# A change to a kernel

A Trainium2 kernel in raw Bass. Each change is traced through the code before it is run; then its result is given, and at the end why.

## The inputs

From the reference program:

~~~python
D_MODEL = 1024
BATCH = 1
SEQ = 256
DEPTH = 1
DA_GROUPS = ((128, 1), (512, 4), (2048, 16))
DA_HEADS = 4
DA_HEAD_DIM = 128
DA_WIDTH = DA_HEADS * DA_HEAD_DIM
DA_BLOCK = 128
GLA_HEADS = 4
GLA_KEY_DIM = D_MODEL // 2
GLA_VALUE_DIM = D_MODEL
GLA_DK = GLA_KEY_DIM // GLA_HEADS
GLA_DV = GLA_VALUE_DIM // GLA_HEADS
GLA_GATE_RANK = 16
GLA_GATE_NORMALIZER = 16.0
GLA_CHUNK = 64
N_EXPERTS = 32
TOP_K = 4
D_FF = D_MODEL
SWIGLU_ALPHA = 1.702
SWIGLU_LIMIT = 7.0
MOE_BLOCK = 128
RMS_EPS = 1e-5
NEG_INF = -1e30
IN_SPLITS = (3 * len(DA_GROUPS) * DA_WIDTH, GLA_KEY_DIM, GLA_KEY_DIM, GLA_VALUE_DIM,
             GLA_VALUE_DIM, GLA_GATE_RANK, 2 * D_MODEL)
IN_WIDTH = sum(IN_SPLITS)
IN_OFFSETS = tuple(sum(IN_SPLITS[:i + 1]) for i in range(len(IN_SPLITS) - 1))
kernel_name = "hybrid_dilated_gla_moe_block"
_drawn_inputs = setup_inputs
def setup_inputs(seed: int = 0) -> dict:
    key = jax.random.key(seed)
    ks = jax.random.split(key, 17)
    f32 = jnp.float32
    def nrm(k, shape, fan_in):
        return jax.random.normal(k, shape, f32) * (fan_in ** -0.5)
    def gain(k, shape):
        return 1.0 + 0.02 * jax.random.normal(k, shape, f32)
    def small(k, shape, scale):
        return scale * jax.random.normal(k, shape, f32)
    return {
        'x': jax.random.normal(ks[0], (BATCH, SEQ, D_MODEL), f32),
        'ln1_w': gain(ks[1], (DEPTH, D_MODEL)),
        'w_in': nrm(ks[2], (DEPTH, D_MODEL, IN_WIDTH), D_MODEL),
        'w_gk2': nrm(ks[3], (DEPTH, GLA_GATE_RANK, GLA_KEY_DIM), GLA_GATE_RANK),
        'b_gk2': small(ks[4], (DEPTH, GLA_KEY_DIM), 0.1),
        'gla_norm_w': gain(ks[5], (DEPTH, GLA_DV)),
        'w_proj_a': nrm(ks[6], (DEPTH, DA_WIDTH, D_MODEL), DA_WIDTH),
        'w_proj_b': nrm(ks[7], (DEPTH, GLA_VALUE_DIM, D_MODEL), GLA_VALUE_DIM),
        'w_out': nrm(ks[8], (DEPTH, D_MODEL, D_MODEL), D_MODEL),
        'ln2_w': gain(ks[9], (DEPTH, D_MODEL)),
        'w_router': nrm(ks[10], (DEPTH, D_MODEL, N_EXPERTS), D_MODEL),
        'b_router': small(ks[11], (DEPTH, N_EXPERTS), 0.01),
        'w_up': nrm(ks[12], (DEPTH, N_EXPERTS, D_MODEL, 2 * D_FF), D_MODEL),
        'b_up': small(ks[13], (DEPTH, N_EXPERTS, 2 * D_FF), 0.02),
        'w_down': nrm(ks[14], (DEPTH, N_EXPERTS, D_FF, D_MODEL), D_FF),
        'b_down': small(ks[15], (DEPTH, N_EXPERTS, D_MODEL), 0.02),
        'lnf_w': gain(ks[16], (D_MODEL,)),
    }
def setup_inputs(seed=0):
    import zlib
    import numpy as np
    out = dict(_drawn_inputs(seed))
    spreads = {}
    factors = {'b_up': 5.306, 'b_down': 6.133, 'lnf_w': 2.859}
    for name, (base, spread) in spreads.items():
        noise = np.random.default_rng([zlib.crc32(name.encode()), seed]).standard_normal(out[name].shape)
        drawn = base * np.exp(spread * noise) if base else spread * noise
        out[name] = __import__('jax').numpy.asarray(drawn.astype(out[name].dtype))
    for name, factor in factors.items():
        out[name] = (out[name] * factor).astype(out[name].dtype)
    return out
~~~

## The kernel

This version passes the check below. Parts that the changes do not touch are left out, as marked.

~~~python
from contextlib import ExitStack
import concourse.bass as bass
from concourse import mybir
ALU = mybir.AluOpType
ACT = mybir.ActivationFunctionType
AX_X = mybir.AxisListType.X
F32 = mybir.dt.float32
F32R = mybir.dt.float32r
BF16 = mybir.dt.bfloat16
I32 = mybir.dt.int32
P = 128
D = 1024
SEQ = 256
TT = SEQ // P
KT = D // P
GROUPS = ((128, 1), (512, 4), (2048, 16))
NG = len(GROUPS)
NH = 4
DK = 128
DV = 256
CH = 64
NCH = SEQ // CH
RANK = 16
GLR_PARTS = 4
E = 32
TOPK = 4
CAP = 64
# ... lines 28 to 34 left out
QKV_CHUNKS = 3 * NG
C_GQ, C_GK, C_GV, C_GOG, C_MERGE, C_PA, C_PB, C_WO, DENSE = 9, 10, 11, 13, 15, 19, 20, 22, 24
UNITS = 2 * DENSE
PROJ_UNITS = 2 * C_PA
U_PA, U_PB, U_WO = 2 * C_PA, 2 * C_PB, 2 * C_WO
# ... lines 40 to 42 left out
HP = P // 2
# ... lines 44 to 48 left out
SPLITS = 3
# ... lines 50 to 63 left out
S_GLR, S_Z, S_GL, S_GLA, S_OBT = 15, 25, 29, 30, 35
def layer(nc, x, ln1_w, w_in, w_gk2, b_gk2, gla_norm_w, w_proj_a, w_proj_b, w_out,
          ln2_w, w_router, b_router, w_up, b_up, w_down, b_down, lnf_w, out):
    ctx = ExitStack()
    with ctx:
        def sb(name, shape, dt=F32):
            return ctx.enter_context(nc.sbuf_tensor(name, shape, dt))
        def sem(name):
            return ctx.enter_context(nc.semaphore(name))
# ... lines 73 to 78 left out
        h_sb = sb("h_sb", [P, TT, D])
        xnT = sb("xnT", [P, KT, SEQ])
# ... lines 81 to 119 left out
        gk2_head = [arena[32 * h:32 * h + RANK, T0 + 3328:T0 + 3328 + DK] for h in range(NH)]
# ... lines 121 to 130 left out
        sel_g = at(M0 + 1920, 2 * TT * CAP).rearrange("p (t s) -> p t s", t=TT)
# ... lines 132 to 135 left out
        sel0 = sel_g[:, :, 0:CAP]
        selT = moe_r("selT", [P, 2, SEQ], 2 * SEQ)
# ... lines 138 to 141 left out
        gates = at(M0 + 1344, TT * NEXT).rearrange("p (t n) -> p t n", t=TT)
        selT_f = at(M0 + 1664, SEQ)
        shared = sb("shared", [P, 1088])
        masks = shared[:, 0:ROW_COLS // 2].bitcast(BF16)
        gla_w = shared[:, 576:576 + DV]
# ... lines 147 to 152 stand in the diff
        slot_no = sb("slot_no", [P, P])
        pick = sb("pick", [P, NEXT])
        vec_r = sb("vec_r", [KT + NH, P])
        vecT = sb("vecT", [P, 2 * KT + NH])
# ... lines 157 to 162 stand in the diff
        epsc = sb("epsc", [P, 1])
        ssq = sb("ssq", [P, 2])
        ssq4 = sb("ssq4", [P, TT, 3])
        warm = sb("warm", [P, 2])
        slot_no1 = sb("slot_no1", [P, CAP])
# ... lines 168 to 190 left out
        sel = sb("sel", [P, TT, CAP], BF16)
        g_slot = sb("g_slot", [P, 2])
        pickL = sb("pickL", [P, UNROLL, CAP], BF16)
        ones64 = sb("ones64", [P, CAP])
        banks = ctx.enter_context(nc.psum_tensor("ps", [P, 8, 512], F32))
        ps = [banks[:, i, :] for i in range(8)]
        slot_loaded = [sem(f"slot_loaded{i}") for i in range(RING)]
        chunk_in = [sem(f"chunk_in{i}") for i in range(PLACES)]
        chunk_used, half_used = sem("chunk_used"), sem("half_used")
        early_in = [sem(f"early_in{i}") for i in range(6)]
        ln2P_in, second_half_in = sem("ln2P_in"), sem("second_half_in")
        x_in = [sem(f"x_in{t}") for t in range(TT)]
        last_part_in, last_half_in, ln1_in, ln1_ps, xs_ok = (
            sem(n) for n in ("last_part_in", "last_half_in", "ln1_in", "ln1_ps", "xs_ok"))
        part_in = [sem(f"part_in{c}") for c in range(DENSE_RING + 3)] + [second_half_in]
        vec_in, glr_in, bias_in, router_in, glaw_in, lnf_in = (
            sem(n) for n in ("vec_in", "glr_in", "bias_in", "router_in", "glaw_in", "lnf_in"))
        ident_ok, dist_ok, const_ok, mask_ok = (sem(n) for n in ("ident_ok", "dist_ok", "const_ok", "mask_ok"))
        vecT_ps, vecT_ok = sem("vecT_ps"), sem("vecT_ok")
        early_ok, ssq_ok, sq1_ok, root_ok, rstd_ok, diag_ok, xT_ps = (
            sem(n) for n in ("early_ok", "ssq_ok", "sq1_ok", "root_ok", "rstd_ok", "diag_ok", "xT_ps"))
        w_part_ok = sem("w_part_ok")
        w_high_ok, w_low_ok, x_high_ok, x_low_ok = (
            sem(n) for n in ("w_high_ok", "w_low_ok", "x_high_ok", "x_low_ok"))
        proj_done, proj_out, tile_done = sem("proj_done"), sem("proj_out"), sem("tile_done")
        added = sem("added")
        oa_high_ok, oa_low_ok, ob_low_ok, mixed_low_ok = (
# ... lines 218 to 225 stand in the diff
            sem(n) for n in ("sig_ok", "o_ssq", "o_root", "o_norm", "obT_ps", "obT_ok"))
        h2_ok, h2_ssq, h2_root, h2_rstd, xs2_ok, x2T_ps, x2T_ok = (
            sem(n) for n in ("h2_ok", "h2_ssq", "h2_root", "h2_rstd", "xs2_ok",
                             "x2T_ps", "x2T_ok"))
        hi_ok, mid_ok = sem("hi_ok"), sem("mid_ok")
        low_ok = [sem(f"low_ok{t}") for t in range(TT)]
        res_ok = [sem(f"res_ok{t}") for t in range(TT)]
        wo_half, part_ok, sel0_ok, xin_half_ps, xin_half_ok = (
            sem(n) for n in ("wo_half", "part_ok", "sel0_ok", "xin_half_ps", "xin_half_ok"))
        lg_ps, lg_shift, lg_exp, taken_ok, count_ps, turns_ok = (
            sem(n) for n in ("lg_ps", "lg_shift", "lg_exp", "taken_ok", "count_ps", "turns_ok"))
        resets_ok, ssq4_ok = sem("resets_ok"), sem("ssq4_ok")
        sel_g_ok = sem("sel_g_ok")
        sel_ok, pick_ok, xin_ps, xin_ok, selT_ps, selT_out, selT_ok = (
            sem(n) for n in ("sel_ok", "pick_ok", "xin_ps", "xin_ok", "selT_ps", "selT_out", "selT_ok"))
        glu_ok, sig_done, act_ok, actT_ps, actT_ok = (
            sem(n) for n in ("glu_ok", "sig_done", "act_ok", "actT_ps", "actT_ok"))
        y_out, y_ok = sem("y_out"), sem("y_ok")
        last_root, stored = sem("last_root"), sem("stored")
        a_tile, mix_ok, mixT_ps, mix_high_ok = (sem(n) for n in ("a_tile", "mix_ok", "mixT_ps", "mix_high_ok"))
        last_rstd, out_ok = sem("last_rstd"), sem("out_ok")
        sum_ps, last_sq, scaled_ok, normed_ok = (
            sem(n) for n in ("sum_ps", "last_sq", "scaled_ok", "normed_ok"))
        SUM_BANK = (6, 7, 4, 5)
        dve_step, dve_turn, act_step = (sem(n) for n in ("dve_step", "dve_turn", "act_step"))
# ... lines 251 to 337 left out
        def glr_part(g):
            return glrT[0:RANK, :] if g == 0 else xnT[0:RANK, 2 + g, :]
        @block.sync
        def _(sp):
            for t in range(TT):
                sp.dma_start(h_sb[:, t, :], x[0, t * P:t * P + P, :]).then_inc(x_in[t], 16)
            def small_loads():
                sp.dma_start(vec_r[0:KT, :], ln2_w[0].rearrange("(k p) -> k p", p=P)).then_inc(vec_in, 16)
                sp.dma_start(vec_r[KT:KT + NH, :], b_gk2[0].rearrange("(k p) -> k p", p=P)).then_inc(vec_in, 16)
                sp.dma_start(glr_w[:, :, :],
                             w_in[0].rearrange("(k p) n -> p k n", p=P)[:, :, GLR_COL:GLR_COL + RANK]).then_inc(glr_in, 16)
                for h in range(NH):
                    sp.dma_start(gk2_head[h], w_gk2[0][:, h * DK:h * DK + DK]).then_inc(glr_in, 16)
                sp.dma_start(router_w[:, :, :], w_router[0].rearrange("(k p) n -> p k n", p=P)).then_inc(router_in, 16)
# ... lines 352 to 357 left out
            for c in range(DENSE):
                if c == DENSE_RING:
                    sp.dma_start(bias_f[:, 0:2 * D], b_up[0]).then_inc(bias_in, 16)
                    sp.dma_start(bias_f[:, 2 * D:3 * D], b_down[0]).then_inc(bias_in, 16)
# ... lines 362 to 393 left out
            for n in range(SPLITS):
# ... lines 395 to 398 left out
                sp.wait_ge(proj_done, UNITS - SPLITS + n + 1)
# ... lines 400 to 489 left out
            sp.dma_start(lnf, lnf_w.rearrange("(a n) -> a n", a=1).broadcast_to([P, D])).then_inc(lnf_in, 16)
# ... lines 491 to 496 left out
        def _(pool):
            pool.memset(ident[:, :], 0.0).then_inc(ident_ok, 1)
            pool.wait_ge(ident_ok, 1)
            pool.affine_select(out=ident[:, :], in_=ident[:, :], compare_op=ALU.not_equal, fill=1.0, base=0,
                               pattern=[[-1, P]], channel_multiplier=1).then_inc(ident_ok, 1)
            pool.iota(dist[:, 0:P], [[-1, P]], base=0, channel_multiplier=2).then_inc(dist_ok, 1)
            pool.iota(dist[:, P:384], [[-1, SEQ]], base=P, channel_multiplier=2).then_inc(dist_ok, 1)
            pool.iota(dist[:, 384:448], [[-2, HP]], base=0, channel_multiplier=2).then_inc(dist_ok, 1)
            pool.iota(dist[:, 448:576], [[-2, P]], base=P, channel_multiplier=2).then_inc(dist_ok, 1)
            pool.iota(pick_i, [[-1, NEXT]], base=2 * NEXT, channel_multiplier=1).then_inc(dist_ok, 1)
            pool.iota(slot_no[:, :], [[0, 2], [1, CAP]], base=0, channel_multiplier=0,
# ... lines 508 to 519 left out
            pool.iota(slot_no1[:, :], [[1, CAP]], base=1, channel_multiplier=0,
                      allow_small_or_imprecise_dtypes=True).then_inc(const_ok, 1)
            pool.wait_ge(const_ok, 9)
            for g in range(NG - 1):
                pool.memset(probT_far[HP:P, g, :, 0, :], 0.0).then_inc(mask_ok, 1)
            pool.wait_ge(dist_ok, 5)
            pool.tensor_scalar(dist[HP:P, 0:384], dist[HP:P, 0:384], 1 - P, None, ALU.add).then_inc(mask_ok, 1)
            pool.tensor_scalar(dist[HP:P, 384:576], dist[HP:P, 384:576], -P, None, ALU.add).then_inc(mask_ok, 1)
            pool.wait_ge(mask_ok, 4)
            centred = dmod[:, 0:384]
            pool.tensor_scalar(centred, dist[:, 0:384], -HP, None, ALU.add).then_inc(mask_ok, 1)
            pool.wait_ge(mask_ok, 5)
            pool.tensor_tensor(centred, centred, centred, ALU.mult).then_inc(mask_ok, 1)
            pool.wait_ge(mask_ok, 6)
            for cols, d in zip(NEAR_COLS, (slice(0, P), slice(P, 384))):
                pool.tensor_scalar(masks[:, cols], dmod[:, d], float(HP * HP), NEG, ALU.is_gt, ALU.mult).then_inc(mask_ok, 1)
            pool.wait_ge(dist_ok, 4 + NG)
            for g in range(1, NG):
# ... lines 538 to 551 stand in the diff
        def _(act):
            act.dma_start(ln1_r, ln1_w[0].rearrange("(k p) -> k p", p=P)).then_inc(ln1_in, 16)
            act.wait_ge(early_ok, 2)
            act.activation(warm[:, 0:1], epsc[:, 0:1], ACT.Sqrt)
            for t in range(TT):
                act.wait_ge(x_in[t], 16)
                act.activation(xs[:, t, SQ_COLS[t]:D], h_sb[:, t, SQ_COLS[t]:D], ACT.Square,
# ... lines 559 to 561 left out
                act.activation(rstd[:, t:t + 1], ssq[:, t:t + 1], ACT.Sqrt, bias=ssq4[:, t, 0:1], scale=1.0 / D)\
                   .then_inc(root_ok, 1)
            def w_high(u):
                c = u // 2
                if c < DENSE_RING:
                    act.wait_ge(slot_loaded[c] if u % 2 else part_in[c], 16)
                elif u % 2 == 0:
                    act.wait_ge(slot_loaded[c % DENSE_RING], 16 * (c // DENSE_RING + 1))
                if u >= SPLITS:
                    act.wait_ge(proj_done, u - SPLITS + 1)
                act.activation(split_w(u, 0), half_chunk(u), ACT.Copy).then_inc(w_high_ok, 1)
            act.wait_ge(part_in[0], 16)
            act.activation(split_w(0, 0)[:, 0:2, :], half_chunk(0)[:, 0:2, :], ACT.Copy).then_inc(w_part_ok, 1)
            act.wait_ge(lnf_in, 16)
            act.activation(split_w(0, 0)[:, 2:4, :], half_chunk(0)[:, 2:4, :], ACT.Copy).then_inc(w_high_ok, 1)
            act.wait_ge(rstd_ok, 2)
            for t in range(TT):
                act.activation(xs[:, t, 512:D], h_sb[:, t, 512:D], ACT.Copy, scale=rstd[:, t:t + 1]).then_inc(xs_ok, 1)
            act.wait_ge(x_high_ok, 2)
            for k in range(4, KT):
                act.wait_ge(xT_ps, k // 2 + 1)
                act.activation(x_split[:, 0, k, :], ps[2 + k // 2][:, k % 2 * SEQ:k % 2 * SEQ + SEQ], ACT.Copy,
# ... lines 584 to 586 left out
            def projection_out(u):
                c, s = u // 2, u % 2
                if c in NATURAL:
                    if s == 0:
                        return
                    for t in range(TT):
# ... lines 593 to 605 left out
                        act.activation(dst, ps[t][:, :], ACT.Copy).then_inc(proj_out, 1)
                    return
                if c == 0:
                    if s == 0:
                        return
                    for b in range(2):
# ... lines 612 to 615 left out
                        act.activation(qkT[:, c, 0, 2 * b:2 * b + 2, :], ps[b][:, :].rearrange("p (h t) -> p h t", h=2),
                                       ACT.Copy).then_inc(proj_out, 1)
# ... lines 618 to 629 left out
            def probT_out(h):
                act.wait_ge(at_pT_ps, h + 1)
                act.activation(probT_near, ps[6][:, 0:3 * P], ACT.Copy).then_inc(at_pT, 1)
                for g in range(NG - 1):
                    act.activation(probT_far[0:HP, g, :, 0, :],
                                   ps[6][g * HP:g * HP + HP, 3 * P:4 * P].rearrange("p (c j) -> p c j", c=2), ACT.Copy)\
                       .then_inc(at_pT, 1)
                act.activation(probT_far[:, :, :, 1, :], ps[7][:, 0:SEQ].rearrange("p (g c j) -> p g c j", g=NG - 1, c=2),
                               ACT.Copy).then_inc(at_pT, 1)
            def gate_log():
                act.wait_ge(gl_abs, 1)
                act.activation(t2, t2, ACT.Exp, scale=-1.0).then_inc(act_step, 1)
                act.wait_ge(act_step, 1)
                act.activation(t2, t2, ACT.Ln, bias=1.0).then_inc(gl_log, 1)
            def gate_exp():
                act.wait_ge(gl_cum, 1)
                act.activation(t2, t3, ACT.Exp, scale=1.0 / 16.0).then_inc(gl_e, 1)
                act.activation(t4, t3, ACT.Exp, scale=-1.0 / 16.0).then_inc(gl_e, 1)
                act.wait_ge(gl_diff, 1)
                act.activation(t1, t1, ACT.Exp, scale=1.0 / 16.0).then_inc(gl_e, 1)
            def cross_out():
                act.wait_ge(cross_ps, 1)
                act.activation(crossT, ps[6][:, :].rearrange("p (h t) -> p h t", h=NH), ACT.Copy).then_inc(cross_ok, 1)
            def o_evac(t):
# ... lines 654 to 656 left out
                for half in range(2):
                    act.activation(g_o[:, t, half * 512:half * 512 + 512], ps[O_BANK[t][half]][:, :], ACT.Copy)\
                       .then_inc(o_out, 1)
            for u in range(UNITS):
                if u < PROJ_UNITS:
                    projection_out(u)
# ... lines 663 to 670 stand in the diff
                if u >= S_ATT and u < S_ATT + 2 * NH:
                    h, odd = (u - S_ATT) // 2, (u - S_ATT) % 2
                    if odd:
                        probT_out(h)
                        if h + 1 < NH:
                            softmax_exp(h + 1)
# ... lines 677 to 689 stand in the diff
                    cross_out()
                if u == S_GLA:
                    act.wait_ge(proj_out, act_outs(2 * C_MERGE))
                    act.activation(g_o[:, :, :], gog[:, :, :], ACT.Sigmoid).then_inc(sig_ok, 1)
                if u == S_GLA + 1:
# ... lines 695 to 700 left out
                if u == S_OBT:
                    act.wait_ge(oa_low_ok, 1)
                    for j, bank in enumerate((3, 4, 5, 2)):
                        act.wait_ge(obT_ps, j + 1)
                        act.activation(ob_high[:, 2 * j:2 * j + 2, :],
                                       ps[bank][:, :].rearrange("p (k t) -> p k t", k=2), ACT.Copy).then_inc(obT_ok, 1)
                if u == S_OBT - 1:
                    act.wait_ge(o_norm, TT * NH)
                    act.activation(oa_split[:, 0, :, :], oaT[:, :, :], ACT.Copy).then_inc(oa_high_ok, 1)
            act.activation(warm[:, 0:1], epsc[:, 0:1], ACT.Sqrt)
            def squares(n):
                t, first, cols = SHARE[n]
# ... lines 713 to 720 stand in the diff
            squares(4)
            act.wait_ge(ssq4_ok, 5)
            act.wait_ge(part_ok, 1)
            act.activation(rstd[:, 1:2], ssq4[:, 1, 2:3], ACT.Sqrt, bias=ssq[:, 1:2], scale=1.0 / D).then_inc(h2_root, 1)
            for t in range(TT):
                act.wait_ge(h2_rstd, t + 1)
                act.activation(xs2[:, t, :].rearrange("q (c s p) -> q c s p", c=2, s=4),
                               h_sb[:, t, :].rearrange("q (c p s) -> q c s p", c=2, s=4), ACT.Copy,
                               scale=rstd[:, t:t + 1]).then_inc(xs2_ok, 1)
                act.wait_ge(xs2_ok, t + 1)
                act.activation(xs2p[:, 0, t, :], xs2[:, t, :], ACT.Copy).then_inc(hi_ok, 1)
# ... lines 732 to 734 left out
            for t in range(TT):
                act.wait_ge(res_ok[t], 1)
                act.activation(xs2p[:, 1, t, :], xs2[:, t, :], ACT.Copy).then_inc(mid_ok, 1)
            act.wait_ge(turns_ok, 1)
            last_turn = act.value_load(turns_i[0:1, 0:1], min_val=TURNS - 1, max_val=TURNS * MAX_ROUNDS - 1)
            def one_hot_out(n1, par, bank=0):
                act.wait_ge(selT_ps, n1)
                act.wait_ge(selT_ok, n1)
                act.activation(selT_f[:, :], ps[bank][:, 0:SEQ], ACT.Copy, accum_out=g_slot[:, par:par + 1])\
# ... lines 744 to 747 left out
            def expert_act(i, u):
# ... lines 749 to 751 left out
                act.activation(actT, ps[2][:, :], ACT.Copy).then_inc(actT_ok, 1)
# ... lines 753 to 767 left out
            act.activation(actT, ps[2][:, :], ACT.Copy).then_inc(actT_ok, 1)
# ... lines 769 to 771 left out
            act.activation(act_last, ps[2][:, :], ACT.Copy).then_inc(actT_ok, 1)
# ... lines 773 to 776 left out
            act.activation(y_split[:, 0, :], ps[3][:, :], ACT.Copy, scale=g_slot[:, 0:1]).then_inc(y_out, 1)
            act.wait_ge(chunk_used, last_turn * TURN_CHUNKS + down_end(UNROLL - 1, True))
            act.wait_ge(selT_out, n_last(4))
            act.activation(y_last[:, 0, :], ps[1][:, :], ACT.Copy, scale=g_slot[:, 1:2]).then_inc(y_out, 1)
# ... lines 781 to 794 left out
            act.activation(h_sb[:, 1, 512:D], h_sb[:, 1, 512:D], ACT.Copy, scale=rstd[:, 1:2]).then_inc(normed_ok, 1)
            act.wait_ge(normed_ok, 1)
            act.dma_start(out[0].rearrange("(t p) c -> p t c", p=P)[:, 1, 512:D], h_sb[:, 1, 512:D]).then_inc(stored, 16)
            act.wait_ge(stored, 16 * 4)
        @block.vector
        def _(dve):
            steps = [0]
# ... lines 802 to 804 left out
            def then(ins):
                steps[0] += 1
                ins.then_inc(dve_step, 1)
                dve.wait_ge(dve_step, steps[0])
            dve.memset(ones[:, :], 1.0).then_inc(early_ok, 1)
            dve.memset(epsc[:, :], EPS).then_inc(early_ok, 1)
            def x_inverse(t):
# ... lines 812 to 814 left out
                dve.tensor_scalar(diag[:, t, :], ident[:, :], rstd[:, t:t + 1], None, ALU.mult).then_inc(diag_ok, 1)
            def x_squares(t):
                dve.wait_ge(x_in[t], 16)
                dve.tensor_tensor_reduce(xs[:, t, 0:SQ_COLS[t]], h_sb[:, t, 0:SQ_COLS[t]], h_sb[:, t, 0:SQ_COLS[t]],
                                         1.0 / D, EPS, ALU.mult, ALU.add, ssq4[:, t, 0:1]).then_inc(ssq_ok, 1)
            x_squares(0)
            dve.wait_ge(ident_ok, 2)
# ... lines 822 to 873 left out
            def share_T(n):
                t, first, cols = SHARE[n]
                at_col = 256 if n == 4 else 0
                return t, first // P, cols // P, ps[B_BANK[min(n, 3)]][:, at_col:at_col + cols]
            def router_side(n):
                t, k, tiles, bank = share_T(n)
                dve.wait_ge(x2T_ps, n + 1)
                dve.tensor_tensor(xnT[:, k:k + tiles, t * P:t * P + P], bank.rearrange("p (k t) -> p k t", k=tiles),
                                  ln2T[:, k:k + tiles].unsqueeze(2).broadcast_to([P, tiles, P]), ALU.mult)\
                   .then_inc(x2T_ok, 1)
            def residual(n):
                t, first, cols = SHARE[n]
                if t == 0:
                    dve.wait_ge(tile_done, tiles_done(C_WO + n // 2))
                elif n == 3:
                    dve.wait_ge(wo_half, 1)
                else:
                    dve.wait_ge(proj_done, U_WO + 2 if n == 1 else UNITS)
                part = h_sb[:, t, first:first + cols]
                dve.tensor_tensor(part, ps[WO_BANK[n]][:, 0:cols], part, ALU.add)\
                   .then_inc(h2_ok, 1)
            def top_four(t):
                dve.wait_ge(lg_ps, t + 1)
# ... lines 897 to 902 stand in the diff
                                              op0=ALU.is_equal, op1=ALU.mult))
                step(dve.tensor_scalar(taken[:, t, :], logit(t), fourth, -1.0, ALU.is_ge, ALU.add))
                dve.wait_ge(dve_step, steps[0] - 1)
                step(dve.tensor_tensor_scan(n_tied[:, t, :], ones64[:, 0:8 + E], tied[:, t, :], 0.0, ALU.mult, ALU.add))
# ... lines 907 to 912 stand in the diff
                then(dve.tensor_tensor(chosen[:, t:t + 1], taken[:, t, 0:1], rstd[:, t:t + 1], ALU.mult))
            def first_slots(t):
                dve.wait_ge(count_ps, t + 1)
                dve.tensor_scalar(sel0[:, t, :], slot_no1[:, :], ps[3][:, t * E:t * E + 1], chosen[:, t:t + 1],
                                  ALU.is_equal, ALU.mult).then_inc(sel0_ok, 1)
# ... lines 918 to 926 left out
            def largest(h):
# ... lines 928 to 930 left out
                for t, cols in enumerate(TILE_COLS):
                    then(dve.tensor_tensor_reduce(prob[:, cols], ps[3 + t][:, 0:cols.stop - cols.start], masks[:, cols],
                                                  scale, -3.0e38, ALU.add, ALU.max, a_max[:, t:t + 1]))
# ... lines 934 to 939 left out
            def attention_out(h):
                dve.wait_ge(at_o_ps, h + 1)
                dve.tensor_copy(oaT[:, h, :].rearrange("p (t j c) -> p t j c", t=TT, c=2),
                                ps[2][:, 0:SEQ].rearrange("p (t c j) -> p t j c", t=TT, c=2)).then_inc(at_o, 1)
            def mix_low(j):
                for t in range(TT):
                    dve.wait_ge(mix_high_ok, TT * j + t + 1)
                    part = (slice(4 * j, 4 * j + 4), slice(t * P, t * P + P))
# ... lines 948 to 951 left out
            def gate_logits():
                dve.wait_ge(z_ps, 1)
# ... lines 954 to 956 left out
                dve.scalar_tensor_tensor(out=t2, in0=t1, scalar=-1.0, in1=t1, op0=ALU.mult, op1=ALU.max)\
                   .then_inc(gl_abs, 1)
            def gate_sums():
                dve.wait_ge(gl_log, 1)
                then(dve.scalar_tensor_tensor(out=t1, in0=t1, scalar=0.0, in1=t2, op0=ALU.min, op1=ALU.subtract))
                dve.wait_ge(resets_ok, 2)
                dve.tensor_tensor_scan(t3, resets, t1, 0.0, ALU.mult, ALU.add).then_inc(gl_cum, 1)
                dve.wait_ge(gl_cum, 1)
                cum = t3.rearrange("p (a c) -> p a c", c=CH)
                dve.tensor_tensor(t1.rearrange("p (a c) -> p a c", c=CH),
                                  cum[:, :, CH - 1:CH].broadcast_to([P, NH * NCH, CH]), cum, ALU.subtract)\
                   .then_inc(gl_diff, 1)
            def gate_products():
                dve.wait_ge(gl_e, 2)
# ... lines 971 to 976 left out
                dve.wait_ge(gl_e, 3)
                then(dve.tensor_tensor(gkT, gkT, t1, ALU.mult))
                for i, (edge, src) in enumerate(((k_edge, gkT), (q_edge, gqT))):
                    dve.tensor_tensor(edge.rearrange("p h (c s) -> p h c s", c=2),
                                      src.rearrange("p (h c s) -> p h c s", h=NH, c=NCH)[:, :, 2 * i:2 * i + 2, :],
                                      decay[:, i, :, :].unsqueeze(3).broadcast_to([P, NH, 2, CH]), ALU.mult)\
                       .then_inc(gl_ops, 1)
            def halves_added(u):
                c, s = u // 2, u % 2
                if c == 1:
                    if s:
                        for m in range(4):
# ... lines 989 to 992 left out
                            dve.tensor_reduce(qkT[:, 1, 0, m, :], ps[2 + m].rearrange("p (i t) -> p t i", i=2),
                                              AX_X, ALU.add).then_inc(added, 1)
                    return
                for m in range(2):
# ... lines 997 to 1006 left out
                    dve.tensor_reduce(dst, ps[m].rearrange("p (i t) -> p t i", i=2), AX_X, ALU.add).then_inc(added, 1)
            for u in range(UNITS):
                if by_weights(u):
                    halves_added(u)
                if U_PB <= u < U_WO and (u - U_PB) % 2:
                    j = (u - U_PB) // 2
                    for t in range(TT):
                        part = merge[:, 1, j, t, :]
# ... lines 1015 to 1019 left out
                        dve.tensor_tensor(part, merge[:, 0, j, t, :], part, ALU.add).then_inc(mix_ok, 1)
# ... lines 1021 to 1064 left out
                if u == S_GLA + 2:
                    dve.wait_ge(o_out, 4)
                    for t in range(TT):
                        for h in range(NH):
                            o = g_o[:, t, h * DV:h * DV + DV]
                            n = NH * t + h
                            squares = at(TMP0 + 2048 + n * DV, DV)
# ... lines 1072 to 1074 left out
                    dve.wait_ge(dve_step, steps[0])
                    dve.sem_inc(o_ssq, 1)
# ... lines 1077 to 1096 left out
                if U_PA <= u < U_PB:
                    dve.wait_ge(proj_out, act_outs(PROJ_UNITS))
                    for t in range(TT):
# ... lines 1100 to 1103 left out
                        part = merge[:, 0, u - U_PA, t, :]
                        then(dve.tensor_tensor(part, part, ps[A_BANK[2 * (u - U_PA) + t]][:, :], ALU.mult))
# ... lines 1106 to 1108 left out
            def gathered(par):
                dve.tensor_tensor(xin[:, par, :, :], ps[2][:, :].rearrange("p (k s) -> p k s", k=KT),
                                  ln2P[:, :].unsqueeze(2).broadcast_to([P, KT, CAP]), ALU.mult).then_inc(xin_ok, 1)
# ... lines 1112 to 1116 left out
            residual(0)
            residual(1)
            router_side(0)
            router_side(1)
            residual(2)
            router_side(2)
            dve.wait_ge(ssq4_ok, 3)
            dve.tensor_reduce(ssq[:, 0:1], ssq4[:, 0, 0:2], AX_X, ALU.add).then_inc(h2_ssq, 1)
            residual(3)
            inverse_root(0)
            router_side(3)
            dve.wait_ge(router_in, 32)
            dve.wait_ge(ssq4_ok, 4)
# ... lines 1130 to 1138 stand in the diff
            dve.tensor_tensor(gate[:, :, :], ranked[:, :, 8:8 + E], ranked[:, :, 0:1].broadcast_to([P, TT, E]),
                              ALU.subtract)\
               .then_inc(lg_shift, 1)
            then(dve.tensor_scalar(slots[:, :, 0:E], place1[:, :, :], -1.0, None, ALU.add))
            def choose_slots(n):
                for t in range(TT):
                    dve.tensor_scalar(sel[:, t, :], slot_no[:, 0:CAP], slots[:, t, bass.ds(n, 1)], None,
# ... lines 1146 to 1155 left out
            for half, ready in enumerate((xin_half_ps, xin_ps)):
                tiles, count = slice(half * 2, 2 + half * 6), 2 + half * 4
                dve.wait_ge(ready, 1)
                dve.tensor_tensor(xin[:, 0, tiles, :],
                                  ps[(4, 2)[half]][:, 0:count * CAP].rearrange("p (k s) -> p k s", k=count),
                                  ln2P0[:, tiles].unsqueeze(2).broadcast_to([P, count, CAP]), ALU.mult)\
# ... lines 1162 to 1184 left out
            dve.sem_inc(turns_ok, 1)
# ... lines 1186 to 1245 left out
            for q in (2, 3):
                cols = slice((q % 2) * 512, (q % 2) * 512 + 512)
                dve.wait_ge(sum_ps, q + 1)
                dve.tensor_tensor(h_sb[:, 1, cols], ps[SUM_BANK[q]][:, :], lnf[:, cols], ALU.mult).then_inc(scaled_ok, 1)
# ... lines 1250 to 1256 left out
            dve.tensor_scalar(h_sb[:, 1, 0:512], h_sb[:, 1, 0:512], rstd[:, 1:2], None, ALU.mult).then_inc(out_ok, 1)
        @block.tensor
        def _(pe):
            def mm(dst, lhsT, rhs, start, stop):
                return pe.matmul(dst, lhsT, rhs, start=start, stop=stop, skip_group_check=True)
# ... lines 1262 to 1266 left out
            pe.wait_ge(ident_ok, 2)
            pe.wait_ge(ln1_in, 16)
            pe.transpose(ps[6][:, 0:KT], ln1_r, ident[0:KT, 0:KT]).then_inc(ln1_ps, 1)
# ... lines 1270 to 1327 left out
            def projection(u):
# ... lines 1329 to 1342 left out
                if c in NATURAL:
                    first = u % 2 == 0
                    tokens = [slice(t, SEQ, 2) if c < QKV_CHUNKS and c > 2 else slice(t * P, t * P + P) for t in range(TT)]
# ... lines 1346 to 1356 left out
                for m in range(2):
                    bank_free(u, m)
                    for k in range(KT):
                        w = [split_w(u, i)[:, k, m * P:m * P + P] for i in range(2)]
                        mm(ps[m], w[0], x_both[:, k, :, :].rearrange("p i t -> p (i t)"), k == 0, False)
                        ins = mm(ps[m][:, 0:SEQ], w[1], x_split[:, 0, k, :], False, k == KT - 1)
# ... lines 1363 to 1388 left out
                ins.then_inc(proj_done, 1)
            def mix_transposed(j):
                pe.wait_ge(mix_ok, TT * j + TT)
                for t in range(TT):
                    for k in range(4):
# ... lines 1394 to 1412 stand in the diff
                    for g in range(NG):
                        cols = FAR_COLS[t][g - 1] if g else NEAR_COLS[t]
                        cols = slice(cols.start - TILE_COLS[t].start, cols.stop - TILE_COLS[t].start)
                        for c in range(2):
                            keys = qkT[:, 1, g, h, c:(t + 1) * P:2] if g else qkT[:, 1, g, h, 0:(t + 1) * P]
                            ins = mm(ps[3 + t][c * HP:c * HP + HP, cols], qkT[:, 0, g, h, t * P + c:t * P + P:2], keys,
                                     True, True)
                ins.then_inc(at_score, 1)
            def at_transposes(h):
                pe.wait_ge(at_prob, 2 * (h + 1))
                blocks = [NEAR_COLS[0], slice(256, 384), slice(384, 512), slice(128, 256), *FAR_COLS[1]]
                for n, cols in enumerate(blocks):
                    ins = pe.transpose(ps[6 + n // 4][:, n % 4 * P:n % 4 * P + P], prob[:, cols], ident[:, :])
                ins.then_inc(at_pT_ps, 1)
            def at_values(h):
# ... lines 1428 to 1433 left out
                cols = slice(h * DK, h * DK + DK)
                mm(ps[2][:, 0:SEQ], v_at[:, 0, 0, cols], probT_near[:, 0:SEQ], True, False)
                mm(ps[2][:, P:SEQ], v_at[:, 0, 1, cols], probT_near[:, SEQ:3 * P], False, False)
                out_T = ps[2][:, 0:SEQ].rearrange("p (t c j) -> p c t j", t=TT, c=2)
                for g in range(1, NG):
                    for c in range(2):
                        ins = mm(out_T[:, c, :, :], v_at[:, g, c, cols], probT_far[:, g - 1, c, :, :], False,
# ... lines 1441 to 1456 left out
            def gla_within(t, done):
                for h in range(NH):
                    ins = mm(o_bank(t, h), attT[:, NH * t + h, :], gv[:, t, h * DV:h * DV + DV], h % 2 == 0, done)
                return ins
            def gla_across():
                for h in range(NH):
                    ins = mm(o_bank(1, h), crossT[:, h, :], gv[:, 0, h * DV:h * DV + DV], False, True)
                ins.then_inc(o_ps, 1)
            first_projection()
            for u in range(PROJ_UNITS):
# ... lines 1467 to 1470 left out
                if u == 3:
                    pe.wait_ge(vec_in, 32)
                    nv = KT + NH
                    pe.transpose(ps[6][:, 0:nv], vec_r[:, :], ident[0:nv, 0:nv]).then_inc(vecT_ps, 1)
# ... lines 1475 to 1484 left out
                if u == S_GLR:
                    pe.wait_ge(glr_in, 16 + 16 * NH)
                    for k in range(0, KT, GLR_PARTS):
                        for i in (1, 0):
                            for g in range(GLR_PARTS):
                                last = k + GLR_PARTS == KT and i == 0
# ... lines 1491 to 1499 stand in the diff
                    ins.then_inc(z_ps, 1)
                if u == S_GL:
                    pe.wait_ge(gl_ops, 2)
                    for t in range(TT):
# ... lines 1504 to 1513 left out
                if u == S_OBT:
                    pe.wait_ge(o_norm, TT * NH)
                    for j, bank in enumerate((3, 4, 5, 2)):
                        for n in range(4):
                            k, t = 2 * j + n // 2, n % 2
                            ins = pe.transpose(ps[bank][:, n * P:n * P + P], g_o[:, t, k * P:k * P + P], ident[:, :])
                        ins.then_inc(obT_ps, 1)
            def h_transposed(n):
                pe.wait_ge(h2_ok, n + 1)
                t, first, cols = SHARE[n]
                at_col = 256 if n == 4 else 0
                for m in range(cols // P):
# ... lines 1526 to 1537 stand in the diff
                if u == U_PB + 2:
                    mix_transposed(0)
            def half_bank(bank, half):
                return ps[bank][half * CAP:half * CAP + CAP, :]
            def bias(bank, n, first):
                for half in range(2):
                    mm(half_bank(bank, half), pickL[:, n, :],
# ... lines 1545 to 1547 left out
            def up_bias(m):
                for bank, first in ((0, 0), (1, D)):
                    for half in range(2):
                        mm(half_bank(bank, half), pickL[:, m % UNROLL, :], hidden_half(bias_p[:, first:first + D], half),
                           True, False)
            def keep_warm(count):
                for _ in range(count):
                    mm(ps[0][:, :], ones[:, :], bias_p[:, 0:512], True, True)
            def first_gather(t, tiles):
# ... lines 1557 to 1564 stand in the diff
                if (u - U_WO) % 2:
                    ins.then_inc(tile_done, 1)
                if u == U_WO:
                    mix_transposed(1)
                if u < U_WO + 2:
                    mixers_out(u, 1).then_inc(proj_done, 1)
            mixers_out(UNITS - 2, 1, 0, 256)
            pe.wait_ge(h2_ok, 2)
            mixers_out(UNITS - 2, 1, 256, 256).then_inc(proj_done, 1)
            h_transposed(0)
# ... lines 1575 to 1591 stand in the diff
            first_gather(0, range(0, 6))
            pe.wait_ge(pick_ok, 2)
            bias(FIRST_BANK[0], 0, 0)
            bias(FIRST_BANK[1], 0, D)
            pe.wait_ge(taken_ok, 2)
            mm(ps[3][:, E:2 * E], upto[:, :], taken_b[:, 1, :], True, False)
            mm(ps[3][:, E:2 * E], ones[:, :], taken_b[:, 0, :], False, True).then_inc(count_ps, 1)
# ... lines 1599 to 1602 left out
            def gather():
                for k in range(KT):
                    for n in range(PIECES * TT):
                        ins = mm(ps[2][:, k * CAP:k * CAP + CAP], xs2p[:, n // TT, n % TT, k * P:k * P + P],
                                 sel[:, n % TT, :], n == 0, n == PIECES * TT - 1)
                ins.then_inc(xin_ps, 1)
            def one_hot_transposed(n_gated, bank=0):
                pe.wait_ge(sel_g_ok, n_gated)
                for t in range(TT):
                    ins = pe.transpose(ps[bank][:, t * P:t * P + P], sel_g[:, t, :], ident[:, :])
                ins.then_inc(selT_ps, 1)
            def scatter(par, t, piece, first=False):
                for half in range(2):
                    rows = slice(half * CAP, half * CAP + CAP)
                    mm(ps[SUM_BANK[2 * t + half]][:, :], selT[rows, par, t * P:t * P + P], y_split[rows, piece, :],
# ... lines 1618 to 1825 left out
~~~

## The check

Each version is built for the chip and then run in the instruction-level simulator with its race detector on. The run must end, and the outputs must be finite and agree with the reference within bounds. A version can fail by a data race, a semaphore race, a deadlock, NaN or inf, wrong values, a read of memory that it has not written, or a refusal by the build. The simulator fills memory that was never written with NaN and refuses most reads of bytes that still belong to an earlier tile. The race detector takes semaphore waits and drains, with what follows from them, as order. Queue order serves between TensorE's matmuls and transposes, except in the row-tile case below; on another engine it does not order a compute instruction's write after an earlier compute instruction's read, whatever the distance. It also counts as data races, when nothing orders them, two engines on one PSUM bank and 32-partition quadrant, reads included; two matmuls from different row tiles of one tiling mode into one bank and quadrant; and two Pool instructions in which different Q7 cores both read or both write the same 16 partitions, the cores being counted from each operand's start partition. A wait on an engine's compute instruction covers its earlier compute instructions. Most reads of SBUF or PSUM bytes last written under another tensor's name are refused, padding included.

## Change 1, to the kernel above

~~~diff
--- before.py
+++ after.py
@@ -147,6 +147,7 @@
         causal = shared[:, 832:832 + P].bitcast(I32)
         glr_w = shared[:, 960:960 + P].rearrange("p (k r) -> p k r", k=KT)
         lnf = shared[:, 0:D]
+        fold = shared[:, D:D + E]
         ident = sb("ident", [P, P])
         upto = sb("upto", [P, P], BF16)
         ones = sb("ones", [P, P], BF16)
@@ -157,6 +158,7 @@
         ln2P = sb("ln2P", [P, KT])
         ln2P0 = sb("ln2P0", [P, KT])
         glrT = sb("glrT", [P, SEQ])
+        lg_part = glrT[:, :]
         router_w = sb("router_w", [P, KT, E])
         router_b = sb("router_b", [P, E])
         bias_p = sb("bias_p", [P, 3 * D], BF16)
@@ -218,8 +220,9 @@
             sem(n) for n in ("oa_high_ok", "oa_low_ok", "ob_low_ok", "mixed_low_ok"))
         at_score, at_max, at_exp, at_prob, at_pT_ps, at_pT, at_o_ps, at_o = (
             sem(n) for n in ("at_score", "at_max", "at_exp", "at_prob", "at_pT_ps", "at_pT", "at_o_ps", "at_o"))
-        glr_ps, glr_ok, z_ps, gl_abs, gl_log, gl_cum, gl_e, gl_diff, gl_ops = (
-            sem(n) for n in ("glr_ps", "glr_ok", "z_ps", "gl_abs", "gl_log", "gl_cum", "gl_e", "gl_diff", "gl_ops"))
+        lg_read = sem("lg_read")
+        groups_ps, groups_ok, z_ps, gl_abs, gl_log, gl_cum, gl_e, gl_diff, gl_ops = (
+            sem(n) for n in ("groups_ps", "groups_ok", "z_ps", "gl_abs", "gl_log", "gl_cum", "gl_e", "gl_diff", "gl_ops"))
         att_zero, att_ps, cross_ps, att_ok, cross_ok, o_ps, o_out = (
             sem(n) for n in ("att_zero", "att_ps", "cross_ps", "att_ok", "cross_ok", "o_ps", "o_out"))
         sig_ok, o_ssq, o_root, o_norm, obT_ps, obT_ok = (
@@ -538,14 +541,18 @@
                 for t, d in enumerate((slice(0, HP), slice(HP, 192))):
                     pool.tensor_scalar(masks[:, FAR_COLS[t][g - 1]], left_over[g - 1][:, d], 0.0, NEG, ALU.is_gt, ALU.mult)                        .then_inc(mask_ok, 1)
             for g in range(1, GLR_PARTS):
-                pool.wait_ge(glr_ok, GLR_PARTS + g - 1)
-                pool.tensor_tensor(glr_part(0), glr_part(0), glr_part(g), ALU.add).then_inc(glr_ok, 1)
+                pool.wait_ge(groups_ok, GLR_PARTS + g - 1)
+                pool.tensor_tensor(glr_part(0), glr_part(0), glr_part(g), ALU.add).then_inc(groups_ok, 1)
             pool.wait_ge(at_o, NH)
             pool.memset(resets, 1.0).then_inc(resets_ok, 1)
             pool.wait_ge(resets_ok, 1)
             pool.memset(resets.rearrange("p (a c) -> p a c", c=CH)[:, :, 0:1], 0.0).then_inc(resets_ok, 1)
             pool.wait_ge(z_ps, 1)
             pool.memset(attT[:, :, :], 0.0).then_inc(att_zero, 1)
+            pool.tensor_tensor(fold, ident[:, 0:E], ident[:, E:2 * E], ALU.add).then_inc(ident_ok, 1)
+            for g in range(2, P // E):
+                pool.wait_ge(ident_ok, g + 1)
+                pool.tensor_tensor(fold, fold, ident[:, g * E:g * E + E], ALU.add).then_inc(ident_ok, 1)
             pool.wait_ge(proj_done, U_PB)
             pool.memset(selT[:, 1, :].bitcast(F32), 0.0).then_inc(selT_ok, 1)
         @block.scalar
@@ -663,8 +670,9 @@
                 if u == U_WO:
                     mix_high(1)
                 if u == S_Z + 2:
+                    w_high(u + SPLITS - 1)
                     gate_exp()
-                if u + SPLITS < UNITS:
+                if u != S_Z + 1 and u + SPLITS < UNITS:
                     w_high(u + SPLITS)
                 if u == U_PB + 2:
                     mix_high(0)
@@ -677,13 +685,13 @@
                     elif h == 0:
                         softmax_exp(0)
                 if u == S_GLR:
-                    act.wait_ge(glr_ps, GLR_PARTS)
+                    act.wait_ge(groups_ps, GLR_PARTS)
                     for g in range(GLR_PARTS):
-                        act.activation(glr_part(g), ps[5][32 * g:32 * g + RANK, 0:SEQ], ACT.Copy).then_inc(glr_ok, 1)
+                        act.activation(glr_part(g), ps[5][32 * g:32 * g + RANK, 0:SEQ], ACT.Copy).then_inc(groups_ok, 1)
                 if u == S_Z - 3:
-                    act.wait_ge(glr_ok, 2 * GLR_PARTS - 1)
+                    act.wait_ge(groups_ok, 2 * GLR_PARTS - 1)
                     for h in range(1, NH):
-                        act.activation(glrT[32 * h:32 * h + RANK, :], glr_part(0), ACT.Copy).then_inc(glr_ok, 1)
+                        act.activation(glrT[32 * h:32 * h + RANK, :], glr_part(0), ACT.Copy).then_inc(groups_ok, 1)
                 if u == S_Z:
                     gate_log()
                 if u == S_GL:
@@ -713,8 +721,11 @@
                 act.wait_ge(h2_ok, n + 1)
                 act.activation(at(TMP0 + t * D + first, cols), h_sb[:, t, first:first + cols], ACT.Square,
                                accum_out=ssq4[:, t, n // 2:n // 2 + 1]).then_inc(ssq4_ok, 1)
-            for n in range(3):
-                squares(n)
+            squares(0)
+            squares(1)
+            act.wait_ge(groups_ps, GLR_PARTS + P // E)
+            act.activation(lg_part, ps[2][:, 0:SEQ], ACT.Copy).then_inc(groups_ok, 1)
+            squares(2)
             act.wait_ge(h2_ssq, 1)
             act.activation(rstd[:, 0:1], ssq[:, 0:1], ACT.Sqrt, bias=epsc[:, 0:1], scale=1.0 / D).then_inc(h2_root, 1)
             squares(3)
@@ -897,6 +908,8 @@
                 then(dve.scalar_tensor_tensor(out=logit(t), in0=ps[6][:, t * E:t * E + E],
                                               scalar=rstd[:, t:t + 1], in1=router_b[:, :],
                                               op0=ALU.mult, op1=ALU.add))
+                if t == 0:
+                    dve.sem_inc(lg_read, 1)
                 then(dve.max(ranked[:, t, 0:8], logit(t)))
                 fourth = ranked[:, t, TOPK - 1:TOPK]
                 step(dve.scalar_tensor_tensor(out=tied[:, t, :], in0=ranked[:, t, :], scalar=fourth, in1=unit[:, :],
@@ -907,6 +920,8 @@
                 dve.wait_ge(dve_step, steps[0] - 1)
                 then(dve.scalar_tensor_tensor(out=taken[:, t, :], in0=logit(t), scalar=fourth, in1=taken[:, t, :],
                                               op0=ALU.is_gt, op1=ALU.add))
+                if t == 0:
+                    residual(4)
                 dve.tensor_tensor(taken_b[:, t, :], n_tied[:, t, 8:8 + E], taken[:, t, :], ALU.is_le)\
                    .then_inc(taken_ok, 1)
                 then(dve.tensor_tensor(taken[:, t, :], n_tied[:, t, 8:8 + E], taken[:, t, :], ALU.is_le))
@@ -1130,9 +1145,8 @@
             then(dve.tensor_reduce(ssq[:, 1:2], ssq4[:, 1, 0:2], AX_X, ALU.add))
             dve.tensor_scalar(ssq[:, 1:2], ssq[:, 1:2], 1.0 / D, EPS, ALU.mult, ALU.add).then_inc(part_ok, 1)
             top_four(0)
-            residual(4)
+            router_side(4)
             first_slots(0)
-            router_side(4)
             inverse_root(1)
             top_four(1)
             first_slots(1)
@@ -1394,19 +1408,19 @@
                         ins = pe.transpose(ps[MIX_BANK[j][t]][:, k * P:k * P + P], merge[:, 1, j, t, k * P:k * P + P],
                                            ident[:, :])
                     ins.then_inc(mixT_ps, 1)
-            def mixers_out(u, t, first=0, cols=512):
+            def mixers_out(u, t, first=0, cols=512, steps=range(4)):
                 pe.wait_ge(w_low_ok, u + 1)
                 n = u - U_WO
                 pe.wait_ge(mixed_low_ok, 2 if n % 2 == 0 else 3 + t)
                 bank = ps[WO_BANK[n // 2 * 2 + t + (first > 0)]]
-                for k in range(4):
+                for k in steps:
                     kk = 4 * (n % 2) + k
                     ins = product(bank[:, 0:cols], [part[:, kk, t * P:t * P + P] for part in (mixed_high, mixed_low)],
                                   [split_w(u, i)[:, k, first:first + cols] for i in range(2)], kk == 0, kk == KT - 1)
                 return ins
             def at_scores(h):
                 if h == 0:
-                    pe.wait_ge(glr_ok, GLR_PARTS)
+                    pe.wait_ge(groups_ok, GLR_PARTS)
                     pe.wait_ge(proj_out, act_outs(2 * QKV_CHUNKS - 2))
                     pe.wait_ge(added, dve_outs(2 * QKV_CHUNKS))
                 for t in range(TT):
@@ -1491,9 +1505,9 @@
                                 ins = mm(ps[5][32 * g:32 * g + RANK, 0:SEQ], glr_w[:, k + g, :],
                                          x_split[:, i, k + g, :].bitcast(F32), k == 0 and i == 1, last)
                                 if last:
-                                    ins.then_inc(glr_ps, 1)
+                                    ins.then_inc(groups_ps, 1)
                 if u == S_Z:
-                    pe.wait_ge(glr_ok, 2 * GLR_PARTS + NH - 2)
+                    pe.wait_ge(groups_ok, 2 * GLR_PARTS + NH - 2)
                     pe.wait_ge(glr_in, 16 + 16 * NH)
                     for h in range(NH):
                         ins = mm(ps[3 + h][:, 0:SEQ], gk2_head[h], glrT[32 * h:32 * h + RANK, :], True, True)
@@ -1526,12 +1540,23 @@
                     ins = pe.transpose(ps[B_BANK[min(n, 3)]][:, at_col + m * P:at_col + m * P + P],
                                        h_sb[:, t, first + m * P:first + m * P + P], ident[:, :])
                 ins.then_inc(x2T_ps, 1)
+            def logits_by_groups():
+                pe.wait_ge(x2T_ok, 2)
+                for k in range(P // E):
+                    mm(ps[2][k * E:k * E + E, 0:SEQ], router_w[:, k, :], xnT[:, k, :], True, True)\
+                      .then_inc(groups_ps, 1)
+            def groups_folded():
+                pe.wait_ge(ident_ok, 1 + P // E)
+                pe.wait_ge(groups_ok, 2 * GLR_PARTS + NH - 1)
+                for t in range(TT):
+                    mm(ps[6][:, t * E:t * E + E], lg_part[:, t * P:t * P + P], fold, t == 0, False)
             def logits(n):
                 pe.wait_ge(x2T_ok, n + 1)
                 t, first, cols = SHARE[n]
                 for k in range(first // P, (first + cols) // P):
-                    ins = mm(ps[6][:, t * E:t * E + E], xnT[:, k, t * P:t * P + P], router_w[:, k, :],
-                             k == 0 and t == 0, k == KT - 1)
+                    for part in (slice(0, HP), slice(HP, P)):
+                        tokens = slice(t * P + part.start, t * P + part.stop)
+                        ins = mm(ps[6][part, t * E:t * E + E], xnT[:, k, tokens], router_w[:, k, :], False, k == KT - 1)
                 return ins
             for u in range(U_PA, U_WO):
                 (branch_a if u < U_PB else branch_b)(u)
@@ -1557,8 +1582,10 @@
                 for k in tiles:
                     first = (k // 2) * 2 * P + k % 2
                     at_col = (k if k < 2 else k - 2) * CAP
-                    ins = mm(ps[4 if k < 2 else 2][:, at_col:at_col + CAP], h_sb[:, t, first:first + 2 * P - 1:2],
-                             sel0[:, t, :], t == 0 and k in (0, 2), t == 1)
+                    for half in range(2):
+                        begin = first + half * P
+                        ins = mm(ps[4 if k < 2 else 2][half * HP:half * HP + HP, at_col:at_col + CAP],
+                                 h_sb[:, t, begin:begin + P - 1:2], sel0[:, t, :], t == 0 and k in (0, 2), t == 1)
                 return ins
             for u in range(U_WO, UNITS - 1):
                 ins = mixers_out(u, 0)
@@ -1575,17 +1602,19 @@
             h_transposed(1)
             mixers_out(UNITS - 1, 0).then_inc(tile_done, 1)
             pe.wait_ge(router_in, 32)
-            logits(0)
+            logits_by_groups()
+            mixers_out(UNITS - 1, 1, 0, 256, range(1))
             h_transposed(2)
-            mixers_out(UNITS - 1, 1, 0, 256).then_inc(wo_half, 1)
-            logits(1)
+            mixers_out(UNITS - 1, 1, 0, 256, range(1, 4)).then_inc(wo_half, 1)
+            groups_folded()
             h_transposed(3)
             logits(2).then_inc(lg_ps, 1)
             mixers_out(UNITS - 1, 1, 256, 256).then_inc(proj_done, 1)
+            pe.wait_ge(lg_read, 1)
+            logits(3)
+            h_transposed(4)
             pe.wait_ge(taken_ok, 1)
             mm(ps[3][:, 0:E], upto[:, :], taken_b[:, 0, :], True, True).then_inc(count_ps, 1)
-            logits(3)
-            h_transposed(4)
             keep_warm(2)
             logits(4).then_inc(lg_ps, 1)
             pe.wait_ge(sel0_ok, 1)
~~~

### Trace

1. Hunks in order.
 - Views: `fold = shared[:, D:D + E]` (columns 1024:1056) and `lg_part = glrT[:, :]`.
 - Semaphores: `glr_ps`/`glr_ok` become `groups_ps`/`groups_ok`; `lg_read` is new.
 - Pool: `fold` is built by three adds that raise `ident_ok`.
 - ACT loop: `w_high(29)` moves from trip 26 to trip 27. The `groups_*` names change.
 - ACT tail: a copy of ps[2] to `lg_part` goes between squares(1) and squares(2).
 - DVE: `lg_read` is raised, residual(4) moves inside top_four(0), and router_side(4) goes before first_slots(0).
 - PE: `mixers_out` gains `steps`; `logits_by_groups` and `groups_folded` are new; `logits` and `first_gather` are split into halves; the tail is reordered.

2. `fold` bytes. `glr_w` is shared[:, 960:1088], so columns 1024:1056 overlap it. Could Pool overwrite weights still to be read? Pool writes after `pool.wait_ge(z_ps, 1)`. PE raises `z_ps` at S_Z=25, after the `glr_w` matmuls at S_GLR=15, and PE had waited `glr_in` for the DMA. Both read and load come first. `lnf` ends at column 1023. All views belong to one tensor, `shared`.

3. `fold` values and counts. `ident_ok` is 2 after the identity; the first add makes 3. g=2 waits 3 and makes 4; g=3 waits 4 and makes 5. PE waits `1 + P // E` = 5. fold[p,e] is 1 where p mod 32 = e. All adds start at partition 0, so each Q7 core stays on its own rows, and each dependent add has a wait.

4. `groups_ok`: 4 ACT evacuations, 3 Pool adds (7), 3 ACT copies (10), then the `lg_part` copy (11). S_Z waits 2*4+4-2 = 10; `groups_folded` waits 11. `groups_ps`: 4 at S_GLR, 4 more in `logits_by_groups`; ACT waits 8. The old waits of 4 and 7 still precede the later increments. Exact.

5. `lg_part` overwrites glrT. Its last readers are the S_Z matmuls, earlier on PE than the increments that bring `groups_ps` to 8, so the write is ordered. All 128 rows are written from ps[2], whose four quadrants are filled by k=0..3.

6. Group matmuls. Does `x2T_ok >= 2` cover both token tiles of k=0..3? `SHARE` is not printed. The residual and at_col code fit (0,0,512), (1,0,512), (0,512,512), (1,512,256), (1,768,256). With those, router_side(0) and (1) write xnT[:, 0:4, 0:256]. Output is ps[2][32k:32k+32, 0:256], M=32 at legal columns 0/32/64/96, K=128, no differing row tiles. `start=True` clears one quadrant each (PSUM page of the Trainium skill), so the four do not disturb one another.

7. Fold matmul. lhsT `lg_part[:, tP:tP+P]` is [128,128], rhs `fold` [128,32]; output [tokens, experts] is the sum over the four groups. For t=0, start clears the whole bank 6; t=1 with start False finds clear bits and overwrites columns 32:64. logits(2), (3), (4) use start False and add k=4..7 for t=0, k=4,5 and k=6,7 for t=1. Each k is counted once per tile. The halves write partitions 0:64 and 64:128 with 64 tokens each, whose bits the fold matmul set. The operands are fp32 throughout.

8. Bank 6 collision. logits(3) now runs before `taken_ok`. Can it meet the DVE read of t=0? `then(...)` waits for that read's completion, then `dve.sem_inc(lg_read, 1)`; PE waits `lg_read >= 1`. top_four(0) reads no PSUM in bank 6 afterwards. The next read waits for `lg_ps` 2, raised after logits(4).

9. Bank 2. PE reuses it in first_gather, after groups_folded waited 11, so the ACT read has ended. `WO_BANK` and `B_BANK` are not printed. Shares 0 and 1 are fully read by `x2T_ok` 2. WO_BANK[2..4] and B_BANK[2] being other than 2 cannot be checked here; this remains the open risk.

10. Tail progress. PE: group matmuls, mixers k=0, h_transposed(2), mixers 1..3 raise `wo_half`, then wait for ACT's copy. ACT needs squares(0), (1) and `groups_ps` 8, both already possible. DVE residual(3) has `wo_half`; h_transposed(3) gets h2_ok 4; logits(2) raises lg_ps 1; the last mixers raise proj_done to UNITS before PE waits `lg_read`. DVE reads logits, raises lg_read, runs residual(4) (proj_done satisfied, h2_ok 5), then taken_ok 1. PE does logits(3), h_transposed(4), the count. DVE router_side(4) has x2T_ps 5, then first_slots(0) has count_ps 1. PE logits(4) has x2T_ok 5. No cycle.

11. Count matmul into ps[3] now may overlap router_side(4) reading B_BANK[3]. In the passing version h_transposed(4) wrote B_BANK[3] with nothing ordering it against first_slots(0) reading ps[3]; that would have been a race had the bank been 3, so it differs. keep_warm(2) on ps[0] follows h_transposed(4) as before, and residual(4) is already complete. h_transposed(4) shares its bank with share 3, but h2_ok 5 implies router_side(3) finished.

12. Split mixers. For u=UNITS-1, kk = 4 then 5, 6, 7; start is never true and stop comes at 7. The partial sum in WO_BANK[3] continues across h_transposed(2), as it did across other banks' work.

13. `w_high(29)`: trip 26 skips it; trip 27 runs w_high(29), gate_exp, w_high(30), so ring order and `w_high_ok` counts hold. It now follows projection_out(27), which needs PE unit 27, whose high split (w_high_ok 28) came from trip 24. Could DVE block on w_low(29) before something unit 27 needs? Its low split is index 27, an earlier one. Hidden DVE lines 1021 to 1064 leave only a small doubt.

14. first_gather. Half 1 begins at first+128, step 2, 64 columns: together the former 128. For k=7, half 1 is 897:1024. Start at k=0 and k=2 is issued per half, each clearing its own two quadrants; columns k remain disjoint. Bank 4 and bank 2 behave as before.

15. The printed lines show exact counts, ordered reuse and the same sums. The riskiest new access is ACT's read of ps[2] into glrT, closed by `act.wait_ge(groups_ps, GLR_PARTS + P // E)` before and PE's `groups_ok` wait of 11 after. The unseen bank tables are the remaining uncertainty. A pass is expected.

Verdict before the run: it passes the check (chance of passing: 77 in 100).

### Result

The version passed the check.

## Why change 1 passed

A near version failed with a data race:

~~~text
PsumBankConflict: PSUM bank conflict (core 0): DVE READ(ps) and the earlier PE WRITE(ps) both use PSUM bank 6, partitions 0-31, and nothing orders them: the earlier instruction is PE instruction #1615 and engine DVE is only synchronized with PE instructions through #1600.
Prior Instruction I-3870 :  PE Matmult out=[dt.float32@ps_set+3104:[[4096, 64], [1, 32]]] in=[dt.float32@router_w_set+160:[[256, 128], [1, 32]], dt.float32@xnT_set+1408:[[2048, 128], [1, 64]]] start_tensor_calc=False stop_tensor_calc=False tile_size=(128, 64) tile_position=(0, 0) 
[cut]
~~~

From that version to this one:

~~~diff
--- before.py
+++ after.py
@@ -221,4 +221,5 @@
         at_score, at_max, at_exp, at_prob, at_pT_ps, at_pT, at_o_ps, at_o = (
             sem(n) for n in ("at_score", "at_max", "at_exp", "at_prob", "at_pT_ps", "at_pT", "at_o_ps", "at_o"))
+        lg_read = sem("lg_read")
         groups_ps, groups_ok, z_ps, gl_abs, gl_log, gl_cum, gl_e, gl_diff, gl_ops = (
             sem(n) for n in ("groups_ps", "groups_ok", "z_ps", "gl_abs", "gl_log", "gl_cum", "gl_e", "gl_diff", "gl_ops"))
@@ -908,4 +909,6 @@
                                               scalar=rstd[:, t:t + 1], in1=router_b[:, :],
                                               op0=ALU.mult, op1=ALU.add))
+                if t == 0:
+                    dve.sem_inc(lg_read, 1)
                 then(dve.max(ranked[:, t, 0:8], logit(t)))
                 fourth = ranked[:, t, TOPK - 1:TOPK]
@@ -1608,4 +1611,5 @@
             logits(2).then_inc(lg_ps, 1)
             mixers_out(UNITS - 1, 1, 256, 256).then_inc(proj_done, 1)
+            pe.wait_ge(lg_read, 1)
             logits(3)
             h_transposed(4)
~~~

The easiest place to break is PSUM bank 6. `logits(3)` adds token tile 1's scores there, while DVE's `top_four(0)` reads `ps[6][:, t * E:t * E + E]` for tile 0. Different columns do not help: the check counts any two engines on one bank and 32-partition quadrant, and the Trainium skill's PSUM page says to guard by bank and quadrant, not by address.

Before the change, `pe.wait_ge(taken_ok, 1)` stood ahead of `logits(3)`, and `taken_ok` rises only after that DVE read. The change moves `logits(3)` and `h_transposed(4)` above it. What replaces it is `dve.sem_inc(lg_read, 1)`, placed after `then(...)` has waited for the read's completion, with `pe.wait_ge(lg_read, 1)` before `logits(3)`.

The near version lacks exactly these lines. Its message names a PE write at offset 3104 = 6 * 512 + 32, so bank 6, tile 1's columns. `router_w` offset 160 = 5 * 32 and `xnT` offset 1408 = 5 * 256 + 128 give k = 5 and tile 1's first 64 tokens. That fits the first half in `logits(3)`. The DVE instruction is cut off, but the added lines order only DVE work up to the tile 0 read before PE work from `logits(3)` on, and with them the version passed, so the pair is that read and that matmul. `lg_ps` at 1 covers PE only through `logits(2)`. No run shown tests this on a chip.

The trace in hindsight. Step 8 decided it: it asked whether the moved `logits(3)` could meet DVE's tile 0 read in bank 6, and closed it with `lg_read`, the very lines whose absence failed. Step 15 nevertheless ranked ACT's read of ps[2] as the riskiest access, not this one.

Recounts hold: `groups_ok` 4 + 3 + 3 + 1 = 11, `groups_ps` 8, `ident_ok` 5, and `w_high(29)` on trip 27.

Steps 6 and 9 rested on the unprinted `SHARE`, `WO_BANK` and `B_BANK`, and step 8's claim of no later bank 6 read in `top_four(0)` rests on `WO_BANK` too. Step 13 left hidden DVE lines open. The pass settles for the check that these raise no conflict or deadlock, but does not print the tables.

To carry over. When PE work is moved ahead of a semaphore wait, list which other engine's PSUM reads that wait had covered, by bank and 32-partition quadrant. Look for a wait, new or already there, that is met only after each such read has completed.
